# A change to a kernel

A Trainium2 kernel in raw Bass. Each change is traced through the code before it is run; then its result is given, and at the end why.

## The inputs

From the reference program:

~~~python
D_MODEL = 1024
BATCH = 1
SEQ = 1024
DEPTH = 1
D_CONV_A = D_MODEL
D_CONV_B = D_MODEL
K_SHORT = 3
K_CONF = 31
D_IN = 3 * D_CONV_A + 2 * D_CONV_B + 2 * D_MODEL
N_GROUPS = 4
EXPERTS_PER_GROUP = 8
N_EXPERTS = N_GROUPS * EXPERTS_PER_GROUP
TOP_K = 2
D_EXPERT = D_MODEL // 2
BLOCK_ROWS = 128
RMS_EPS = 1e-6
LN_EPS = 1e-5
kernel_name = "hybrid_shortconv_conformer_hmoe_block"
_drawn_inputs = setup_inputs
def setup_inputs(seed: int = 0) -> dict:
    key = jax.random.key(seed)
    ks = jax.random.split(key, 24)
    D, L = D_MODEL, DEPTH
    def nrm(k, shape, scale):
        return jax.random.normal(k, shape, jnp.float32) * scale
    return {
        "x": nrm(ks[0], (BATCH, SEQ, D), 1.0),
        "c": nrm(ks[1], (BATCH, D), 1.0),
        "w_ada": nrm(ks[2], (L, D, 6 * D), 0.5 * D ** -0.5),
        "b_ada": nrm(ks[3], (L, 6 * D), 0.02),
        "g_norm1": 1.0 + nrm(ks[4], (L, D), 0.05),
        "w_in": nrm(ks[5], (L, D, D_IN), D ** -0.5),
        "conv_a": nrm(ks[6], (L, K_SHORT, D_CONV_A), K_SHORT ** -0.5),
        "w_a_out": nrm(ks[7], (L, D_CONV_A, D), D_CONV_A ** -0.5),
        "conv_b": nrm(ks[8], (L, K_CONF, D_CONV_B), K_CONF ** -0.5),
        "b_conv_b": nrm(ks[9], (L, D_CONV_B), 0.02),
        "ln_conv_g": 1.0 + nrm(ks[10], (L, D_CONV_B), 0.05),
        "ln_conv_b": nrm(ks[11], (L, D_CONV_B), 0.02),
        "w_b_out": nrm(ks[12], (L, D_CONV_B, D), D_CONV_B ** -0.5),
        "w_o": nrm(ks[13], (L, D, D), D ** -0.5),
        "g_norm2": 1.0 + nrm(ks[14], (L, D), 0.05),
        "w_router_g": nrm(ks[15], (L, D, N_GROUPS), D ** -0.5),
        "b_router_g": nrm(ks[16], (L, N_GROUPS), 0.01),
        "w_router_e": nrm(ks[17], (L, D, N_EXPERTS), D ** -0.5),
        "b_router_e": nrm(ks[18], (L, N_EXPERTS), 0.01),
        "w_gate": nrm(ks[19], (L, N_EXPERTS, D, D_EXPERT), D ** -0.5),
        "w_up": nrm(ks[20], (L, N_EXPERTS, D, D_EXPERT), D ** -0.5),
        "w_down": nrm(ks[21], (L, N_EXPERTS, D_EXPERT, D), D_EXPERT ** -0.5),
        "g_final": 1.0 + nrm(ks[22], (D,), 0.05),
    }
def setup_inputs(seed=0):
    import zlib
    import numpy as np
    out = dict(_drawn_inputs(seed))
    spreads = {}
    factors = {'b_conv_b': 8.0,
     'ln_conv_g': 6.513,
     'ln_conv_b': 8.0,
     'g_norm2': 3.245,
     'b_router_g': 8.0,
     'b_router_e': 6.962}
    for name, (base, spread) in spreads.items():
        noise = np.random.default_rng([zlib.crc32(name.encode()), seed]).standard_normal(out[name].shape)
        drawn = base * np.exp(spread * noise) if base else spread * noise
        out[name] = __import__('jax').numpy.asarray(drawn.astype(out[name].dtype))
    for name, factor in factors.items():
        out[name] = (out[name] * factor).astype(out[name].dtype)
    return out
~~~

## The kernel

This version passes the check below. Parts that the changes do not touch are left out, as marked.

~~~python
from contextlib import ExitStack
import numpy as np
import concourse.bass as bass
from concourse import mybir
F32 = mybir.dt.float32
F32R = mybir.dt.float32r
I32 = mybir.dt.int32
ALU = mybir.AluOpType
ACT = mybir.ActivationFunctionType
AX_X = mybir.AxisListType.X
P = 128
RMS_EPS = 1e-6
# ... lines 13 to 16 left out
NK = len(KINDS)
# ... lines 18 to 21 left out
PS_SLOT = [0, 1, 2, 3, 0, 1, 2]
# ... lines 23 to 31 left out
def slab_turn(n):
    j = n - 8 * NK
    slot = j % 3
    before = [8 * NK - 4, 8 * NK - 1, 8 * NK - 2][j] if j < 3 else n - 3
    return slot, 8 * W_PER_ROUND[slot] + j // 3, before
def encoder_block(nc, x, c, w_ada, b_ada, g_norm1, w_in, conv_a, w_a_out, conv_b, b_conv_b, ln_g, ln_b,
                  w_b_out, w_o, g_norm2, w_rg, b_rg, w_re, b_re, w_gate, w_up, w_down, g_final, out):
    S, D = x.shape
    KT = D // P
    NT = S // P
    H = S // 2
    KB, KA = conv_b.shape[0], conv_a.shape[0]
    PAD_B, PAD_A = KB // 2, KA // 2
    NG = w_rg.shape[1]
    NE = w_re.shape[1]
# ... lines 47 to 49 left out
    PAIRS = 2 * S
    NBLK = PAIRS // P + NE
    NR = NG + NE
    assert D == S == 1024 and KT == 8 and NT == 8 and F == 512 and NBLK % 2 == 0
    with ExitStack() as ctx:
        base = (nc.sbuf_base + 63) // 64 * 64
        def at(name, offset, shape, dtype):
            return nc.alloc_sbuf_tensor_at(name, shape, dtype, offset=base + offset)
        T4 = 4 * D
# ... lines 59 to 61 left out
        oR = oS + 4 * T4
# ... lines 63 to 89 left out
        rows = at("rows", oR, [P, 4, D], F32)
        GT1, SH2, A2, GT2 = range(4)
# ... lines 92 to 110 left out
        rstd = small("rstd", [P, NT])
# ... lines 112 to 121 left out
        def rt(name, shape, dtype=F32):
            n = int(np.prod(shape[1:])) * 4
            t = at(name, ro[0], shape, dtype)
            ro[0] += (n + 31) // 32 * 32
            assert ro[0] <= oS + T4
            return t
        iota_g = rt("iota_g", [P, NT, NG])
# ... lines 129 to 141 stand in the diff
        cnt_e = rt("cnt_e", [NE, 1])
        cmp_nb = rt("cmp_nb", [NE, NT])
        nb_e = rt("nb_e", [NE, 1])
        nb_b = rt("nb_b", [NE, P])
        tri_i = rt("tri_i", [P, P])
        pend_e = rt("pend_e", [NE, 1])
# ... lines 148 to 159 stand in the diff
        w_tok = at("w_tok", oM + 768, [P, 2, NT], F32)
        idx_all = at("idx_all", oM + 1280, [P, NBLK + 6], I32)
# ... lines 162 to 168 left out
        NCH = 6
        C8 = 2 * D
        e_raw = at("e_raw", 0, [P, NCH, C8], F32)
        e_hi = at("e_hi", NCH * 4 * C8, [P, NCH, C8], F32R)
        e_lo = at("e_lo", 2 * NCH * 4 * C8, [P, NCH, C8], F32R)
        oX = 3 * NCH * 4 * C8
        xT_hi = at("xT_hi", oX, [P, 2, KT * P], F32R)
        xT_lo = at("xT_lo", oX + 2 * T4, [P, 2, KT * P], F32R)
        y_sb = at("y_sb", oX + 4 * T4, [P, 2, D], F32)
        xg = at("xg", oX + 6 * T4, [P, 2, D], F32)
# ... lines 179 to 184 stand in the diff
        yt_hi = at("yt_hi", NCH * 4 * C8, [P, 2, D], F32R)
        yt_lo = at("yt_lo", (NCH + 1) * 4 * C8, [P, 2, D], F32R)
# ... lines 187 to 194 stand in the diff
        def dram(name, shape, dtype=F32):
            return nc.dram_tensor(name, shape, dtype, kind="Internal").ap()
# ... lines 197 to 201 left out
        def sem(name):
            return ctx.enter_context(nc.semaphore(name))
        s_par, s_const, s_fill = sem("params_in"), sem("const_ready"), sem("const_steps")
        s_rows_in, s_g2_in, s_wr_in = sem("bias_rows_in"), sem("gfin_in"), sem("router_in")
# ... lines 206 to 219 left out
        ev2 = sem("evac_out")
        s_ma, sp_ma = sem("ma_ready"), sem("ma_spilled")
        s_m, s_mhi, s_mlo = sem("m_f32"), sem("m_hi"), sem("m_lo")
        s_bc, s_bcev = sem("rows_ps"), sem("rows_act")
        s_ohi, s_olo = sem("wo_hi"), sem("wo_lo")
        s_bk, wo_full = sem("last_out_slab_k"), [sem(f"wo_full{i}") for i in range(4)]
        pe_o, s_x1, s_ss3, s_h2 = sem("pe_o"), sem("x1_ready"), sem("ssq3"), sem("h2_ready")
        sp_x1, sp_h2, s_h2T, s_h2Tc, s_lg, s_lgev = (sem("x1_spilled"), sem("h2_spilled"), sem("h2T_ps"), sem("h2T_sb"),
                                                     sem("logits_ps"), sem("logits_sb"))
        s_exp, s_mask, s_rank, s_tab, s_pos = sem("exp_ready"), sem("mask_ready"), sem("rank_ps"), sem("tab_ready"), sem("pos_ready")
        s_e = sem("exp_in")
        s_nb, s_start, s_pend, s_cmp, s_tabp = sem("blocks_ready"), sem("starts_ps"), sem("ends_ps"), sem("ends_cmp"), sem("tab_ps")
        s_ohr, s_inv = sem("one_hot_rows"), sem("inverse_ps")
        e_full = [sem(f"expert_full{i}") for i in range(NCH)]
        gu_hi, gu_lo, gu_used = sem("gu_hi"), sem("gu_lo"), sem("gu_used")
        d_hi, d_lo, d_used = sem("down_hi"), sem("down_lo"), sem("down_used")
# ... lines 236 to 239 left out
        y_ev, y_st, h2_free, p_step, p_copy, moe_done = sem("y_evac"), sem("y_stored"), sem("h2_free"), sem("pool_step"), sem("pool_copy"), sem("moe_done")
        s_iota, s_oht, s_prev, s_yth, s_ytl, pe_t, f_add, f_norm, f_outp = (
            sem("token_iota"), sem("last_one_hots"), sem("y_prev"), sem("y_tail_hi"), sem("y_tail_lo"), sem("tail_ps"),
            sem("tail_added"), sem("tail_normed"), sem("f_out_pool"))
        f_ssq, f_out, f_st = sem("f_ssq"), sem("f_out"), sem("f_stored")
        a_free, g_free, y_free = sem("short_free"), [sem("gate_a_free"), sem("gate_b_free")], sem("y_free")
        dve_held = sem("dve_held")
        x_full = [sem(f"x_full{i}") for i in range(NT)]
        s_a1, s_hp = sem("modulation_columns"), sem("h_f32_odd")
        sp_step = sem("sync_step")
        s_msq, s_root = sem("mean_square"), sem("root")
        s_lnv, s_lnr = sem("ln_var"), sem("ln_root")
        s_lastk, s_csum, s_sqs = sem("last_slab_k"), sem("conf_sum"), sem("squares_summed")
# ... lines 253 to 266 left out
        def load_tile(sp, m, src):
            if m >= 4:
                sp.wait_ge(st_free[m % 4], m // 4)
            sp.dma_start(tile(m), src).then_inc(st_full[m % 4], 16)
        def wait_tile(eng, m):
            eng.wait_ge(st_full[m % 4], 16 * (m // 4 + 1))
# ... lines 273 to 280 left out
        WO_SLAB = NK * KT + 2 * KT
# ... lines 282 to 285 left out
        def wait_wo(eng, k):
            if k < 3:
                slot, turn, _ = slab_turn(WO_SLAB + k)
                eng.wait_ge(wr_full[slot], 16 * (turn + 1))
            elif k < KT - 1:
                eng.wait_ge(wo_full[k - 3], 16)
            else:
                wait_tile(eng, M_WO)
        @block.sync
        def _(sp):
            def held(s, value):
                sp.wait_ge(s, value)
                sp.sem_inc(sp_step, 1)
            for src, r, n in ((conv_b, 0, KB), (conv_a, ROW_CONV_A, KA), (b_conv_b, ROW_BIAS_B, 1), (ln_g, ROW_LN_G, 1),
                              (ln_b, ROW_LN_B, 1), (g_norm1, ROW_G1, 1), (b_ada[0:2], ROW_SH, 2), (c, ROW_C, 1)):
                sp.dma_start(prow[r:r + n, :], src).then_inc(s_par, 16)
            for i in range(NT):
                sp.dma_start(xn[:, i, :], x[i * P:(i + 1) * P, :]).then_inc(x_full[i], 16)
# ... lines 304 to 306 left out
            sp.dma_start(rows[0:1, :, :], b_ada[2:6].unsqueeze(0)).then_inc(s_rows_in, 16)
# ... lines 308 to 317 left out
            def load_slab(n):
                slot, _, before = slab_turn(n)
                sp.wait_ge(w_lo_done, before + 1 + CREDIT_SLAB)
# ... lines 321 to 331 left out
            for j in range(KT):
# ... lines 333 to 338 left out
                else:
                    k = j - (KT - 3)
                    slot, _, before = slab_turn(WO_SLAB + k)
                    sp.wait_ge(w_lo_done, before + 1 + CREDIT_SLAB)
                    sp.dma_start(wo_raw(k), w_o[k * P:(k + 1) * P, :]).then_inc(wr_full[slot], 16)
            for k in range(3, KT - 1):
                sp.wait_ge(pe_slab, WO_SLAB - 3 + (k - 3) // 2 + 1 + CREDIT_SLAB)
                sp.dma_start(wo_raw(k), w_o[k * P:(k + 1) * P, :]).then_inc(wo_full[k - 3], 16)
            load_tile(sp, M_G2, g_norm2.partition_broadcast(P).rearrange("p a n -> p (a n)"))
            load_tile(sp, M_WO, w_o[(KT - 1) * P:KT * P, :])
            for i in range(NT):
                load_tile(sp, M_XR + i, x[i * P:(i + 1) * P, :])
                if i == 0:
                    sp.wait_ge(pe_slab, n0 + 2 * KT + CREDIT_SLAB)
                    sp.dma_start(w_r[:, :, 0:NG], w_rg.rearrange("(k p) n -> p k n", p=P)).then_inc(s_wr_in, 16)
# ... lines 354 to 362 stand in the diff
                src = w_down[bass.ds(e, 1), 2 * q * P:2 * (q + 1) * P, :].rearrange("a (k p) n -> p (a k) n", p=P)
                sp.dma_start(e_raw[:, 4 + q, :].rearrange("p (k n) -> p k n", k=2), src).then_inc(e_full[4 + q], 16)
            def expert_of(blk):
                return sp.value_load(tab[0:1, bass.ds(blk, 1)], min_val=0, max_val=NE - 1)
            sp.wait_ge(pe_o, NT)
            for q in range(4):
# ... lines 369 to 381 stand in the diff
                        for q in range(4):
                            held(gu_lo, b * 4 + (4 + q + 1))
                            load_gu(q, e_gu)
                    with sp.If(n_blk < b + 3):
                        for q in range(4):
                            sp.wait_ge(gu_lo, b * 4 + (4 + q + 1))
                            sp.sem_inc(e_full[q], 32)
                    e_down = expert_of(b + 1)
                    for q in range(2):
                        held(d_lo, b * 2 + (q + 1))
                        load_down(q, e_down)
            sp.wait_ge(gu_lo, n_blk * 4 + 4)
            sp.wait_ge(moe_done, 1)
# ... lines 395 to 401 stand in the diff
                else:
                    sp.wait_ge(f_out, i + 1 - sum(p < i for p in POOL_TILES))
                sp.dma_start(out[i * P:(i + 1) * P, :], f_o[:, i, :]).then_inc(f_st, 16)
            sp.wait_ge(f_st, 16 * NT)
        @block.gpsimd
        def _(pool):
            g = nc.gpsimd
            steps = [0]
            def step(ins):
                steps[0] += 1
                ins.then_inc(s_fill, 1)
                pool.wait_ge(s_fill, steps[0])
            def held(s, value):
                pool.wait_ge(s, value)
# ... lines 416 to 419 left out
            step(g.affine_select(out=ident[:], in_=ident[:], compare_op=ALU.not_equal, fill=1.0, base=0,
                                 pattern=[[-1, P]], channel_multiplier=1))
            g.memset(rows[:], 0.0).then_inc(s_const, 1)
# ... lines 423 to 458 left out
            step(g.affine_select(out=tri[:], in_=ones[:], compare_op=ALU.is_gt, fill=0.0, base=0,
                                 pattern=[[1, P]], channel_multiplier=-1))
            g.iota(iota_g[:], pattern=[[0, NT], [1, NG]], base=0, channel_multiplier=0, allow_small_or_imprecise_dtypes=True)
            g.iota(iota_e[:], pattern=[[0, NT], [1, EPG]], base=0, channel_multiplier=0, allow_small_or_imprecise_dtypes=True)
            g.iota(thr[:], pattern=[[P, NT]], base=0, channel_multiplier=0, allow_small_or_imprecise_dtypes=True)
            step(g.affine_select(out=tri_i[:], in_=ones[:], compare_op=ALU.is_ge, fill=0.0, base=0,
                                 pattern=[[1, P]], channel_multiplier=-1))
# ... lines 466 to 471 stand in the diff
                pool.wait_ge(s_x1, i + 1)
                pool.dma_start(d_x1[i * P:(i + 1) * P, :], tile(M_XR + i)).then_inc(sp_x1, 16)
                pool.wait_ge(s_h2, i + 1)
                pool.dma_start(d_h2[i * P:(i + 1) * P, :], h2[:, i % 2, :]).then_inc(sp_h2, 16)
                pool.wait_ge(sp_x1, 16 * (i + 1))
                pool.sem_inc(st_free[(M_XR + i) % 4], 1)
                pool.wait_ge(sp_h2, 16 * (i + 1))
                pool.sem_inc(h2_free, 1)
            g.iota(iota_t[:], pattern=[[1, S]], base=0, channel_multiplier=0, allow_small_or_imprecise_dtypes=True).then_inc(s_iota, 1)
# ... lines 481 to 491 left out
            n_blk = pool.value_load(tab[0:1, NBLK:NBLK + 1], min_val=PAIRS // P, max_val=NBLK - 1)
# ... lines 493 to 522 left out
            for n, blk in enumerate((n_before - 1, n_before)):
                g.tensor_copy(tok_t[:, n:n + 1], idx_all[:, bass.ds(blk, 1)]).then_inc(s_oht, 1)
                pool.wait_ge(s_oht, 2 * n + 1)
                g.tensor_scalar(oh_t[n][:], iota_t[:], tok_t[:, n:n + 1], None, ALU.is_equal).then_inc(s_oht, 1)
            n_stored = pool.value_load(tab[0:1, NBLK + 4:NBLK + 5], min_val=PAIRS // P - 2, max_val=NBLK - 3)
            pool.wait_ge(y_st, n_stored * 16)
            pool.sem_inc(moe_done, 1)
# ... lines 530 to 536 stand in the diff
            def take_root(stage, i):
                act.wait_ge(s_msq, stage * NT + i + 1)
# ... lines 539 to 541 left out
            for i in range(NT):
                act.wait_ge(x_full[i], 16)
# ... lines 544 to 546 left out
                a.activation(xn[:, i, :], xn[:, i, :], ACT.Copy, scale=rstd[:, i:i + 1]).then_inc(s_xn, 1)
# ... lines 548 to 550 left out
            def split(n, slot, full, before):
                act.wait_ge(wr_full[slot], full)
                act.wait_ge(pe_slab, before)
                a.copy(w_hi[:, slot, :], w_raw[:, slot, :]).then_inc(w_hi_done, 1)
# ... lines 555 to 560 left out
            def channel(ch, last):
                for kind in range(NK):
                    name = KINDS[kind]
                    src = ps[:, PS_SLOT[kind], :]
                    n_done = ch * NK + (kind + 1 + CREDIT_SLAB)
                    if name == "conf_gate":
                        act.wait_ge(dve_evac, ch * 3 + (1 - 3 + CREDIT_DVE_EVAC))
                        act.wait_ge(pe_slab, n_done)
                        a.activation(sig_v[:], src, ACT.Sigmoid).then_inc(act_evac, 1)
                    if name == "short_c":
                        act.wait_ge(dve_evac, ch * 3 + (2 - 3 + CREDIT_DVE_EVAC))
                        act.wait_ge(pe_slab, n_done)
                        a.copy(c_sb[:], src).then_inc(act_evac, 1)
                    if last and kind == NK - 1:
                        for k in range(KT):
# ... lines 576 to 580 left out
                            a.copy(A_hi[:, k, :], tile(M_A + k)).then_inc(s_ahi, 1)
                    if name in ("gate_a", "gate_b"):
# ... lines 583 to 585 left out
                        a.activation(gate_st[:, q, :], src, ACT.Sigmoid).then_inc(act_evac, 1)
                    k2, over = (kind + 2) % NK, (kind + 2) // NK
# ... lines 588 to 594 left out
            def split2(n):
                if n < n0 + 2 * KT:
                    slot, turn, before = slab_turn(n)
# ... lines 598 to 607 left out
            def conf_hi(k):
                act.wait_ge(s_sw, k + 1)
                a.copy(B_hi[:, k, :], (s2 if k % 2 else ln_sw0)[:]).then_inc(s_bhi, 1)
            for j in range(KT):
                split2(n0 + j + 2)
                if j == 1:
                    for q in (GT1, SH2, A2, GT2):
                        act.wait_ge(s_bc, q + 1)
                        a.copy(rows[:, q, :], ps[:, 2 + q % 2, :]).then_inc(s_bcev, 1)
# ... lines 617 to 629 left out
            def wo_hi(k):
                wait_wo(act, k)
                if k < KT - 1:
                    act.wait_ge(s_bk, k + 1)
                else:
                    act.wait_ge(pe_slab, WO_SLAB + CREDIT_SLAB)
                a.copy(B_hi[:, k, :], wo_raw(k)).then_inc(s_ohi, 1)
            for j in range(KT):
# ... lines 638 to 641 left out
                a.copy(A_hi[:, j, :], s2[:]).then_inc(s_mhi, 1)
                split2(n0 + KT + j + 2)
            wo_hi(KT - 1)
            def h2_copy(i):
# ... lines 646 to 648 left out
                a.copy(s2[:], ps[:, 2, :]).then_inc(s_h2Tc, 1)
# ... lines 650 to 656 left out
            act.wait_ge(s_e, 1)
            a.activation(tg[:], tg[:], ACT.Exp).then_inc(s_exp, 1)
# ... lines 659 to 669 stand in the diff
                    act.wait_ge(d_used, before)
                a.copy(e_hi[:, 4 + q, :], e_raw[:, 4 + q, :]).then_inc(d_hi, 1)
            def x_hi(slot, value):
                act.wait_ge(t_done, value)
                a.copy(xT_hi[:, slot, :], ps[:, 2, :]).then_inc(xThi, 1)
            def h_hi(value):
                act.wait_ge(ht_ps, value)
                a.copy(hT_hi[:].rearrange("p f n -> p (f n)"), ps[:, 3, 0:F]).then_inc(ht_hi, 1)
            def gate(par, value, before):
                act.wait_ge(gu_used, value)
                if before is not None:
                    act.wait_ge(a_h, before)
                a.activation(sg[:], ps[:, par, 0:F], ACT.Sigmoid).then_inc(sgd, 1)
            for q in range(4):
                gu_split(q, 32, None)
            act.wait_ge(s_tab, 1)
            n_blk = act.value_load(tab[0:1, NBLK:NBLK + 1], min_val=PAIRS // P, max_val=NBLK - 1)
# ... lines 687 to 696 stand in the diff
                    for s in range(4):
                        b, par = quad * 4 + (1 + s), (1 + s) % 2
                        def turn():
                            x_hi(1 - par, b + 2)
                            for q in range(2):
                                gu_split(q, b * 32 + 64, b * 4 + (q + 1))
                            h_hi(b)
                            gu_split(2, b * 32 + 64, b * 4 + 3)
                            gate(par, b * 4 + 4, b)
                            gu_split(3, b * 32 + 64, b * 4 + 4)
                            for q in range(2):
                                d_split(q, b * 16 + 16, b * 2 + (q - 1))
                        if s == 0:
                            turn()
                        else:
                            with act.If(b < n_blk):
# ... lines 713 to 717 left out
            a.copy(yt_hi[:, 0, :], y_prev[:]).then_inc(s_yth, 1)
            act.wait_ge(y_ev, n_blk + CREDIT_Y)
            a.copy(yt_hi[:, 1, :], y_last[:]).then_inc(s_yth, 1)
            def normed(n):
                i = POOL_TILES[n]
                act.wait_ge(s_rstd, NT + i // 2 + 1)
                if n >= 2:
                    act.wait_ge(f_outp, n - 1)
                a.activation(f_n[:, n % 2, :], f_x[:, i, :], ACT.Copy, scale=rstd[:, i:i + 1]).then_inc(f_norm, 1)
# ... lines 727 to 729 left out
            for i in range(NT):
# ... lines 731 to 733 left out
                a.activation(f_junk[:, i % 2, :], f_x[:, i, :], ACT.Square, accum_out=ss[:, i:i + 1]).then_inc(f_ssq, 1)
# ... lines 735 to 740 left out
        def _(dve):
            v = nc.vector
            steps = [0]
            def step(ins):
                steps[0] += 1
                ins.then_inc(dv, 1)
                dve.wait_ge(dv, steps[0])
            def held(s, value):
                dve.wait_ge(s, value)
# ... lines 750 to 759 left out
            def split(slot, n_hi):
                dve.wait_ge(w_hi_done, n_hi)
                v.tensor_tensor(w_lo[:, slot, :], w_raw[:, slot, :], w_hi[:, slot, :].bitcast(F32), ALU.subtract).then_inc(w_lo_done, 1)
# ... lines 763 to 809 left out
            for k in range(KT):
# ... lines 811 to 815 left out
                v.tensor_tensor(A_lo[:, k, :], hsc[:, k % 2, :], A_hi[:, k, :].bitcast(F32), ALU.subtract).then_inc(s_hlo, 1)
# ... lines 817 to 822 left out
            def channel(ch, last):
# ... lines 824 to 828 left out
                for kind in range(NK):
                    name = KINDS[kind]
                    src = ps[:, PS_SLOT[kind], :]
# ... lines 832 to 834 left out
                    if name == "conf_value":
                        dve.wait_ge(act_evac, ch * 4 + (1 + CREDIT_ACT_EVAC))
                        dve.wait_ge(pe_slab, n_done)
                        v.tensor_tensor(glu[:, PAD_B:PAD_B + S], src, sig_v[:], ALU.mult).then_inc(dve_evac, 1)
                        dve.wait_ge(dve_evac, ch * 3 + (1 + CREDIT_DVE_EVAC))
                    if name == "short_x":
                        dve.wait_ge(act_evac, ch * 4 + (2 + CREDIT_ACT_EVAC))
                        dve.wait_ge(pe_slab, n_done)
                        v.tensor_tensor(cx[:, PAD_A:PAD_A + S], src, c_sb[:], ALU.mult).then_inc(dve_evac, 1)
# ... lines 844 to 903 left out
            def conf_lo(k):
                dve.wait_ge(s_bhi, k + 1)
                v.tensor_tensor(B_lo[:, k, :], (s2 if k % 2 else ln_sw0)[:], B_hi[:, k, :].bitcast(F32), ALU.subtract).then_inc(s_blo, 1)
# ... lines 907 to 945 left out
            def wo_lo(k):
                dve.wait_ge(s_ohi, k + 1)
                v.tensor_tensor(B_lo[:, k, :], wo_raw(k), B_hi[:, k, :].bitcast(F32), ALU.subtract).then_inc(s_olo, 1)
                dve.wait_ge(s_olo, k + 1)
            for j in range(KT):
# ... lines 951 to 972 left out
                v.tensor_tensor(A_lo[:, j, :], s2[:], A_hi[:, j, :].bitcast(F32), ALU.subtract).then_inc(s_mlo, 1)
# ... lines 974 to 976 left out
            def logits_evac(i):
                dve.wait_ge(s_lg, i + 1)
                dve.wait_ge(s_wr_in, 64)
                v.tensor_tensor(logits[:, i, :], ps[:, 3, 0:NR], b_r[:], ALU.add).then_inc(s_lgev, 1)
            for i in range(NT):
# ... lines 982 to 991 left out
                if i >= 2:
                    dve.wait_ge(h2_free, i - 1)
# ... lines 994 to 996 left out
                v.tensor_tensor(hh, hh, rows[:, SH2, :], ALU.add).then_inc(s_h2, 1)
            logits_evac(NT - 2)
            logits_evac(NT - 1)
            dve.wait_ge(s_lgev, NT)
            dve.wait_ge(s_const, 2)
            def bc(ap, shape):
                return ap.to_broadcast(shape)
# ... lines 1004 to 1013 left out
            step(v.tensor_reduce(row(0), lg, AX_X, ALU.max))
            step(v.tensor_tensor(tg[:], lg, bc(row(0).unsqueeze(2), [P, NT, NG]), ALU.subtract))
            dve.sem_inc(s_e, 1)
            dve.wait_ge(s_exp, 1)
# ... lines 1018 to 1026 stand in the diff
            step(v.tensor_reduce(row(4), le[:], AX_X, ALU.max))
            one_hot(oh_k[:, 1], le[:], row(4), iota_e[:], EPG, te[:])
            step(v.tensor_tensor(row(4), row(4), row(3), ALU.subtract))
# ... lines 1030 to 1034 left out
            for i in range(NT):
                step(v.tensor_tensor(cum[:, i + 1, :], cum[:, i, :], mask[:, i, :], ALU.add))
            dve.sem_inc(s_mask, 1)
            dve.wait_ge(s_exp, 2)
            step(v.tensor_scalar(row(6), row(5), 1.0, None, ALU.add))
# ... lines 1040 to 1063 stand in the diff
                step(v.tensor_tensor(inv_b[:, k, :, 0, :], inv_b[:, k, :, 1, :], bc(tok1[:].unsqueeze(2), [P, NT, NBLK]), ALU.mult))
                step(v.tensor_tensor(inv_b[:, k, :, 1, :], inv_b[:, k, :, 1, :], bc(w_tok[:, k, :].unsqueeze(2), [P, NT, NBLK]), ALU.mult))
                v.tensor_tensor(oh_r[:, k], bc(iota_r[:].unsqueeze(1), [P, NT, P]), bc(rowf[:, k, :].unsqueeze(2), [P, NT, P]),
                                ALU.is_equal).then_inc(s_ohr, 1)
# ... lines 1068 to 1081 stand in the diff
            step(v.scalar_tensor_tensor(tab[:, NBLK + 2:NBLK + 3], par_f[:, 0:1], -2.0, par_f[:, 1:2], ALU.mult, ALU.add))
            dve.wait_ge(s_inv, 1)
            step(v.tensor_scalar(no_row[:], ps[:, 2, 0:NBLK], 0.0, 2.0 * PAIRS, ALU.is_equal, ALU.mult))
            step(v.scalar_tensor_tensor(idx_all[:, 0:NBLK], ps[:, 2, 0:NBLK], -1.0, no_row[:], ALU.add, ALU.add))
# ... lines 1086 to 1094 stand in the diff
            def x_lo(slot, value):
                dve.wait_ge(xThi, value)
                v.tensor_tensor(xT_lo[:, slot, :], ps[:, 2, :], xT_hi[:, slot, :].bitcast(F32), ALU.subtract).then_inc(xTlo, 1)
# ... lines 1098 to 1102 left out
            def h_lo(value):
                dve.wait_ge(ht_hi, value)
                v.tensor_tensor(hT_lo[:].rearrange("p f n -> p (f n)"), ps[:, 3, 0:F],
                                hT_hi[:].rearrange("p f n -> p (f n)").bitcast(F32), ALU.subtract).then_inc(ht_lo, 1)
            def y_out(dst, blk, used):
                dve.wait_ge(d_used, used)
                v.scalar_tensor_tensor(dst, ps[:, 3, :], w_all[:, bass.ds(blk, 1)], rows[:, GT2, :], ALU.mult, ALU.mult).then_inc(y_ev, 1)
            n_blk = dve.value_load(tab[0:1, NBLK:NBLK + 1], min_val=PAIRS // P, max_val=NBLK - 1)
            for q in range(2):
                gu_split(q, q + 1)
            x_lo(0, 1)
            for q in range(2, 4):
# ... lines 1115 to 1123 stand in the diff
                with dve.If(quad * 4 + 1 < n_blk):
                    for s in range(4):
# ... lines 1126 to 1145 left out
            dve.wait_ge(d_lo, n_blk * 2)
            dve.wait_ge(y_ev, n_blk + (CREDIT_Y - 1))
            v.tensor_copy(y_prev[:], y_sb[:, bass.ds(odd, 1), :].rearrange("p a n -> p (a n)")).then_inc(s_prev, 1)
            for n, y in enumerate((y_prev, y_last)):
                if n == 1:
                    y_out(y_last[:], n_blk - 1, n_blk * 2)
                dve.wait_ge(s_yth, n + 1)
                v.tensor_tensor(yt_lo[:, n, :], y[:], yt_hi[:, n, :].bitcast(F32), ALU.subtract).then_inc(s_ytl, 1)
            def added(i):
                dve.wait_ge(pe_t, i + 1)
                dve.wait_ge(x_full[i], 32)
                v.tensor_tensor(f_x[:, i, :], ps[:, i % 4, :], f_x[:, i, :], ALU.add).then_inc(f_add, 1)
            def mean_square(p):
                pr = slice(2 * p, 2 * p + 2)
                dve.wait_ge(f_ssq, 2 * p + 2)
                v.tensor_scalar(msq[:, pr], ss[:, pr], 1.0 / D, RMS_EPS, ALU.mult, ALU.add).then_inc(s_msq, 1)
            def final(p):
# ... lines 1163 to 1167 left out
                step(v.tensor_tensor(newt[:, pr], newt[:, pr], rstd[:, pr], ALU.mult))
                step(v.tensor_scalar(newt[:, pr], newt[:, pr], -0.5, 1.5, ALU.mult, ALU.add))
                v.tensor_tensor(rstd[:, pr], rstd[:, pr], newt[:, pr], ALU.mult).then_inc(s_rstd, 1)
                dve.wait_ge(s_rstd, NT + p + 1)
# ... lines 1172 to 1178 stand in the diff
                if i >= 2 and i % 2 == 0:
                    mean_square(i // 2 - 1)
# ... lines 1181 to 1185 left out
        def _(pe):
# ... lines 1187 to 1273 left out
            for j in range(KT):
# ... lines 1275 to 1280 left out
                for k in range(KT):
# ... lines 1282 to 1287 left out
                    if j == KT - 1 and k < KT - 1:
                        last.then_inc(s_bk, 1)
                last.then_inc(pe_slab, 1)
            def h2_transpose(i):
                pe.wait_ge(s_h2, i + 1)
# ... lines 1293 to 1297 left out
            def router(i):
                pe.wait_ge(s_h2Tc, i + 1)
                pe.wait_ge(s_wr_in, 64)
                if i >= 1:
                    pe.wait_ge(s_lgev, i)
# ... lines 1303 to 1370 left out
            n_blk = pe.value_load(tab[0:1, NBLK:NBLK + 1], min_val=PAIRS // P, max_val=NBLK - 1)
# ... lines 1372 to 1431 left out
def kernel(**inputs):
# ... lines 1433 to 1446 left out
    S, D = arrays["in_x_dram"].shape
# ... lines 1448 to 1451 left out
~~~

## The check

Each version is built for the chip and then run in the instruction-level simulator with its race detector on. The run must end, and the outputs must be finite and agree with the reference within bounds. A version can fail by a data race, a semaphore race, a deadlock, NaN or inf, wrong values, a read of memory that it has not written, or a refusal by the build. The simulator fills memory that was never written with NaN and refuses most reads of bytes that still belong to an earlier tile.

## Change 1, to the kernel above

~~~diff
--- before.py
+++ after.py
@@ -129,13 +129,16 @@
         iota_e = rt("iota_e", [P, NT, EPG])
         thr = rt("thr", [P, NT])
         blk_no = rt("blk_no", [P, NBLK])
+        blk_over = rt("blk_over", [P, NBLK])
+        blk_own = rt("blk_own", [P, NBLK])
+        iota_n = rt("iota_n", [P, NT, NE])
         gsm = rt("gsm", [P, 8, NT])
         oh_g = rt("oh_g", [P, NT, NG])
         tg = rt("tg", [P, NT, NG])
         te = rt("te", [P, NT, EPG])
         le = rt("le", [P, NT, EPG])
         oh_k = rt("oh_k", [P, 2, NT, EPG])
-        big = rt("big", [P, NT, NE])
+        big = rt("big", [P, 2, NT, NE])
         e_k = rt("e_k", [P, 2, NT, NE])
         mask = rt("mask", [P, NT, NE])
         cum = rt("cum", [P, NT + 1, NE])
@@ -148,12 +151,13 @@
         cmp_b = rt("cmp_b", [NE, NBLK + 1])
         posf = rt("posf", [P, 2, NT])
         blk_i = rt("blk_i", [P, 2, NT], I32)
+        own = rt("own", [P, 2, NT])
         blkf = rt("blkf", [P, 2, NT])
         rowf = rt("rowf", [P, 2, NT])
         tok1 = rt("tok1", [P, NT])
-        inv_b = rt("inv_b", [P, 2, NT, 2, NBLK])
         oh_r = at("oh_r", oW, [P, 2, NT, P], F32)
         iota_r = rt("iota_r", [P, P])
+        inv_b = rt("inv_b", [P, 2, NT, 2, NBLK])
         no_row = rt("no_row", [P, NBLK])
         tab = at("tab", oM, [1, 64], I32)
         posi = at("posi", oM + 256, [P, 2, NT], I32)
@@ -179,6 +183,8 @@
         sg = at("sg", oX + 8 * T4, [P, F], F32)
         hid = at("hid", oX + 8 * T4 + 2048, [P, F], F32)
         assert oX + 8 * T4 + 4096 <= oR
+        park = [at("park0", (NCH + 4) * 4 * C8, [P, C8], F32), at("park1", (NCH + 5) * 4 * C8, [P, C8], F32),
+                at("park2", (2 * NCH + 5) * 4 * C8, [P, C8], F32), at("park3", oR + SH2 * T4, [P, C8], F32)]
         f_x = at("f_x", 0, [P, NT, D], F32)
         y_last = at("y_last", 4 * 4 * C8, [P, D], F32)
         y_prev = at("y_prev", 5 * 4 * C8, [P, D], F32)
@@ -187,8 +193,8 @@
         f_junk = at("f_junk", (NCH + 2) * 4 * C8, [P, 2, D], F32)
         f_n = at("f_n", (NCH + 3) * 4 * C8, [P, 2, D], F32)
         f_o = at("f_o", 2 * NCH * 4 * C8, [P, NT, D], F32)
-        iota_t = at("iota_t", oR + SH2 * T4, [P, S], F32)
-        oh_t = [at("oh_prev", oR + GT1 * T4, [P, S], F32R), at("oh_last", oR + A2 * T4, [P, S], F32R)]
+        iota_t = at("iota_t", oR + GT1 * T4, [P, S], F32)
+        oh_t = [at("oh_prev", oR + SH2 * T4, [P, S], F32R), at("oh_last", oR + A2 * T4, [P, S], F32R)]
         tok_t = at("tok_t", oM + 2688, [P, 2], F32)
         par_f = at("par_f", oM + 2720, [1, 2], F32)
         ps = ctx.enter_context(nc.psum_tensor("ps", [P, 4, S], F32))
@@ -354,9 +360,10 @@
                     sp.dma_start(w_r[:, :, NG:NR], w_re.rearrange("(k p) n -> p k n", p=P)).then_inc(s_wr_in, 16)
                     sp.dma_start(b_r[:, 0:NG], b_rg.partition_broadcast(P).rearrange("p a n -> p (a n)")).then_inc(s_wr_in, 16)
                     sp.dma_start(b_r[:, NG:NR], b_re.partition_broadcast(P).rearrange("p a n -> p (a n)")).then_inc(s_wr_in, 16)
-            def load_gu(q, e):
+            def load_gu(q, e, parked=False):
                 for part, w in ((0, w_gate), (1, w_up)):
-                    dst = e_raw[:, q, part * D:(part + 1) * D].rearrange("p (k n) -> p k n", k=2)
+                    raw = park[q] if parked else e_raw[:, q, :]
+                    dst = raw[:, part * D:(part + 1) * D].rearrange("p (k n) -> p k n", k=2)
                     src = w[bass.ds(e, 1), 2 * q * P:2 * (q + 1) * P, :].rearrange("a (p k) n -> p (a k) n", p=P)
                     sp.dma_start(dst, src).then_inc(e_full[q], 16)
             def load_down(q, e):
@@ -369,13 +376,23 @@
                 load_gu(q, 0)
             for q in range(2):
                 load_down(q, 0)
+            for q in range(2):
+                load_gu(q, 1, True)
+            sp.wait_ge(s_h2, NT)
+            load_gu(3, 1, True)
+            sp.wait_ge(s_lgev, NT)
+            sp.wait_ge(sp_h2, 16 * NT)
+            load_gu(2, 1, True)
+            for q in range(4):
+                sp.wait_ge(e_full[q], 64)
+                sp.wait_ge(gu_lo, q + 1)
+                load_gu(q, 2)
+            for q in range(2):
+                sp.wait_ge(d_lo, q + 1)
+                load_down(q, 1)
             sp.wait_ge(s_tab, 1)
-            n_blk = sp.value_load(tab[0:1, NBLK:NBLK + 1], min_val=PAIRS // P, max_val=NBLK - 1)
-            e_one = sp.value_load(tab[0:1, 1:2], min_val=0, max_val=NE - 1)
-            for q in range(4):
-                sp.wait_ge(gu_lo, q + 1)
-                load_gu(q, e_one)
-            with sp.Fori(0, NBLK) as b:
+            n_blk = sp.value_load(tab[0:1, NBLK:NBLK + 1], min_val=NE, max_val=NBLK - 1)
+            with sp.Fori(1, NBLK) as b:
                 with sp.If(b + 1 < n_blk):
                     with sp.If(b + 2 < n_blk):
                         e_gu = expert_of(b + 2)
@@ -395,7 +412,7 @@
             for i in range(NT):
                 sp.dma_start(f_x[:, i, :], d_x1[i * P:(i + 1) * P, :]).then_inc(x_full[i], 16)
             sp.wait_ge(s_oht, 4)
-            sp.dma_start(rows[:, SH2, :], g_final.partition_broadcast(P).rearrange("p a n -> p (a n)")).then_inc(s_g2_in, 16)
+            sp.dma_start(rows[:, GT1, :], g_final.partition_broadcast(P).rearrange("p a n -> p (a n)")).then_inc(s_g2_in, 16)
             for i in range(NT):
                 if i in POOL_TILES:
                     sp.wait_ge(f_outp, POOL_TILES.index(i) + 1)
@@ -466,6 +483,10 @@
             g.iota(iota_r[:], pattern=[[1, P]], base=0, channel_multiplier=0, allow_small_or_imprecise_dtypes=True)
             g.iota(tok1[:], pattern=[[P, NT]], base=1, channel_multiplier=1, allow_small_or_imprecise_dtypes=True)
             g.iota(blk_no[:], pattern=[[1, NBLK]], base=0, channel_multiplier=0, allow_small_or_imprecise_dtypes=True)
+            g.iota(blk_over[:], pattern=[[1, NBLK]], base=-NE, channel_multiplier=0, allow_small_or_imprecise_dtypes=True)
+            g.iota(iota_n[:], pattern=[[0, NT], [1, NE]], base=0, channel_multiplier=0, allow_small_or_imprecise_dtypes=True)
+            step(g.memset(blk_own[:], 0.0))
+            step(g.iota(blk_own[:, 0:NE], pattern=[[1, NE]], base=0, channel_multiplier=0, allow_small_or_imprecise_dtypes=True))
             step(g.memset(cum[:, 0, :], 0.0))
             pool.sem_inc(s_const, 1)
             for i in range(NT):
@@ -530,7 +551,7 @@
             pool.wait_ge(s_g2_in, 16)
             for n, i in enumerate(POOL_TILES):
                 pool.wait_ge(f_norm, n + 1)
-                g.tensor_tensor(f_o[:, i, :], f_n[:, n % 2, :], rows[:, SH2, :], ALU.mult).then_inc(f_outp, 1)
+                g.tensor_tensor(f_o[:, i, :], f_n[:, n % 2, :], rows[:, GT1, :], ALU.mult).then_inc(f_outp, 1)
         @block.scalar
         def _(act):
             a = nc.scalar
@@ -659,11 +680,11 @@
             act.wait_ge(s_e, 2)
             a.activation(gsm[:, 5, :], gsm[:, 4, :], ACT.Exp).then_inc(s_exp, 1)
             a.activation(act_warm[:], ident[:, 0:1], ACT.Sigmoid).then_inc(s_warm, 1)
-            def gu_split(q, full, before):
+            def gu_split(q, full, before, parked=False):
                 act.wait_ge(e_full[q], full)
                 if before is not None:
                     act.wait_ge(gu_used, before)
-                a.copy(e_hi[:, q, :], e_raw[:, q, :]).then_inc(gu_hi, 1)
+                a.copy(e_hi[:, q, :], park[q][:] if parked else e_raw[:, q, :]).then_inc(gu_hi, 1)
             def d_split(q, full, before):
                 act.wait_ge(e_full[4 + q], full)
                 if before is not None:
@@ -687,10 +708,11 @@
             x_hi(0, 1)
             x_hi(1, 2)
             for q in range(3):
-                gu_split(q, 64, q + 1)
+                gu_split(q, 64, q + 1, True)
             gate(0, 4, None)
-            gu_split(3, 64, 4)
+            gu_split(3, 64, 4, True)
             for q in range(2):
+                act.wait_ge(gu_lo, 4 + q + 1)
                 d_split(q, 16, None)
             with act.Fori(0, NBLK // 4) as quad:
                 with act.If(quad * 4 + 1 < n_blk):
@@ -1018,9 +1040,9 @@
             step(v.tensor_reduce(row(1), tg[:], AX_X, ALU.add))
             step(v.reciprocal(row(1), row(1)))
             one_hot(oh_g[:], lg, row(0), iota_g[:], NG, tg[:])
-            b4 = big[:].rearrange("p i (g e) -> p i g e", g=NG)
+            b4 = big[:, 0].rearrange("p i (g e) -> p i g e", g=NG)
             step(v.tensor_tensor(b4, lexp.rearrange("p i (g e) -> p i g e", g=NG), bc(oh_g[:].unsqueeze(3), [P, NT, NG, EPG]), ALU.mult))
-            step(v.tensor_reduce(le[:], big[:].rearrange("p i (g e) -> p i e g", g=NG), AX_X, ALU.add))
+            step(v.tensor_reduce(le[:], big[:, 0].rearrange("p i (g e) -> p i e g", g=NG), AX_X, ALU.add))
             step(v.tensor_reduce(row(3), le[:], AX_X, ALU.max))
             one_hot(oh_k[:, 0], le[:], row(3), iota_e[:], EPG, te[:])
             step(v.scalar_tensor_tensor(le[:], oh_k[:, 0], NEG, le[:], ALU.mult, ALU.add))
@@ -1040,24 +1062,32 @@
             step(v.reciprocal(row(6), row(6)))
             step(v.tensor_tensor(w_tok[:, 0, :], row(6), row(1), ALU.mult))
             step(v.tensor_tensor(w_tok[:, 1, :], w_tok[:, 0, :], row(5), ALU.mult))
+            both = [P, 2, NT, NE]
+            def of_pair(dst, per_expert):
+                step(v.tensor_tensor(big[:], e_k[:], per_expert, ALU.mult))
+                step(v.tensor_reduce(dst, big[:], AX_X, ALU.add))
+            of_pair(own[:], bc(iota_n[:].unsqueeze(1), both))
             dve.wait_ge(s_rank, 1)
             step(v.tensor_tensor(cnt_e[:], ps[0:NE, 1, 0:1], ident[0:NE, 0:1], ALU.max))
             step(v.tensor_scalar(cmp_nb[:], thr[0:NE, :], cnt_e[:, 0:1], None, ALU.is_lt))
-            step(v.tensor_reduce(nb_e[:], cmp_nb[:], AX_X, ALU.add))
+            step(v.tensor_reduce(nb_e[:], cmp_nb[:, 1:NT], AX_X, ALU.add))
             step(v.tensor_scalar(nb_b[:], ones[0:NE, :], nb_e[:, 0:1], None, ALU.mult))
             dve.sem_inc(s_nb, 1)
-            dve.wait_ge(s_start, 1)
-            step(v.tensor_copy(cum[:, 0, :], ps[:, 3, 0:NE]))
-            step(v.scalar_tensor_tensor(mask[:], bc(cum[:, 0, :].unsqueeze(1), [P, NT, NE]), float(P),
-                                        ps[:, 0, 0:NT * NE].rearrange("p (i e) -> p i e", i=NT), ALU.mult, ALU.add))
-            for k in range(2):
-                step(v.tensor_tensor(e_k[:, k], e_k[:, k], mask[:], ALU.mult))
-                step(v.tensor_reduce(posf[:, k, :], e_k[:, k], AX_X, ALU.add))
+            rank = ps[:, 0, 0:NT * NE].rearrange("p (i e) -> p i e", i=NT)
+            of_pair(posf[:], bc(rank.unsqueeze(1), both))
             step(v.tensor_copy(posi[:], posf[:]))
-            dve.wait_ge(h2_free, NT)
             step(v.tensor_scalar(blk_i[:], posi[:], P.bit_length() - 1, None, ALU.arith_shift_right))
             step(v.tensor_copy(blkf[:], blk_i[:]))
             step(v.scalar_tensor_tensor(rowf[:], blkf[:], -float(P), posf[:], ALU.mult, ALU.add))
+            dve.wait_ge(h2_free, NT)
+            dve.wait_ge(s_start, 1)
+            step(v.tensor_copy(cum[:, 0, :], ps[:, 3, 0:NE]))
+            of_pair(posf[:], bc(cum[:, 0, :].unsqueeze(1).unsqueeze(1), both))
+            step(v.tensor_tensor(posf[:], posf[:], blkf[:], ALU.add))
+            step(v.scalar_tensor_tensor(posf[:], posf[:], float(NE - 1), own[:], ALU.add, ALU.subtract))
+            step(v.tensor_scalar(blkf[:], blkf[:], 1.0, None, ALU.min))
+            step(v.tensor_tensor(posf[:], posf[:], blkf[:], ALU.mult))
+            step(v.tensor_tensor(blkf[:], posf[:], own[:], ALU.add))
             for k in range(2):
                 step(v.tensor_tensor(inv_b[:, k, :, 1, :], bc(blk_no[:].unsqueeze(1), [P, NT, NBLK]),
                                      bc(blkf[:, k, :].unsqueeze(2), [P, NT, NBLK]), ALU.is_equal))
@@ -1068,14 +1098,16 @@
                 if k == 0:
                     dve.wait_ge(s_pend, 1)
                     step(v.tensor_copy(pend_e[:], ps[0:NE, 3, H:H + 1]))
-                    step(v.tensor_scalar(cmp_b[:, 0:NBLK], blk_no[0:NE, :], pend_e[:, 0:1], None, ALU.is_ge))
+                    step(v.tensor_scalar(cmp_b[:, 0:NBLK], blk_over[0:NE, :], pend_e[:, 0:1], None, ALU.is_ge))
                     step(v.tensor_copy(cmp_b[:, NBLK:NBLK + 1], nb_e[:]))
                     dve.sem_inc(s_cmp, 1)
             dve.wait_ge(s_tabp, 1)
-            step(v.tensor_copy(tab[:, NBLK:NBLK + 1], ps[0:1, 1, H + NBLK:H + NBLK + 1]))
-            step(v.tensor_scalar(tab[:, NBLK + 1:NBLK + 2], ps[0:1, 1, H + NBLK:H + NBLK + 1], -1.0, None, ALU.add))
-            v.tensor_scalar(tab[:, 0:NBLK], ps[0:1, 1, H:H + NBLK], float(NE - 1), None, ALU.min).then_inc(s_tab, 1)
-            step(v.tensor_scalar(tab[:, NBLK + 4:NBLK + 5], ps[0:1, 1, H + NBLK:H + NBLK + 1], -2.0, None, ALU.add))
+            over = ps[0:1, 1, H + NBLK:H + NBLK + 1]
+            step(v.tensor_scalar(tab[:, NBLK:NBLK + 1], over, float(NE), None, ALU.add))
+            step(v.tensor_scalar(tab[:, NBLK + 1:NBLK + 2], over, float(NE - 1), None, ALU.add))
+            v.scalar_tensor_tensor(tab[:, 0:NBLK], ps[0:1, 1, H:H + NBLK], float(NE - 1), blk_own[0:1, :], ALU.min,
+                                   ALU.add).then_inc(s_tab, 1)
+            step(v.tensor_scalar(tab[:, NBLK + 4:NBLK + 5], over, float(NE - 2), None, ALU.add))
             step(v.tensor_scalar(tab[:, NBLK + 3:NBLK + 4], tab[:, NBLK:NBLK + 1], 1, None, ALU.arith_shift_right))
             step(v.tensor_copy(par_f[:, 0:1], tab[:, NBLK + 3:NBLK + 4]))
             step(v.tensor_copy(par_f[:, 1:2], tab[:, NBLK:NBLK + 1]))
@@ -1086,9 +1118,9 @@
             v.tensor_copy(w_all[:], ps[:, 2, NBLK:2 * NBLK]).then_inc(s_pos, 1)
             for s, n in ((hd, CREDIT_HID), (y_ev, CREDIT_Y), (y_free, CREDIT_STORE)):
                 dve.sem_inc(s, n)
-            def gu_split(q, value):
+            def gu_split(q, value, parked=False):
                 dve.wait_ge(gu_hi, value)
-                v.tensor_tensor(e_lo[:, q, :], e_raw[:, q, :], e_hi[:, q, :].bitcast(F32), ALU.subtract).then_inc(gu_lo, 1)
+                v.tensor_tensor(e_lo[:, q, :], park[q][:] if parked else e_raw[:, q, :], e_hi[:, q, :].bitcast(F32), ALU.subtract).then_inc(gu_lo, 1)
             def d_split(q, value):
                 dve.wait_ge(d_hi, value)
                 v.tensor_tensor(e_lo[:, 4 + q, :], e_raw[:, 4 + q, :], e_hi[:, 4 + q, :].bitcast(F32), ALU.subtract).then_inc(d_lo, 1)
@@ -1115,9 +1147,10 @@
                 gu_split(q, q + 1)
             x_lo(1, 2)
             for q in range(3):
-                gu_split(q, 4 + q + 1)
+                gu_split(q, 4 + q + 1, True)
             hidden(0, 1)
-            gu_split(3, 8)
+            gu_split(3, 8, True)
+            dve.wait_ge(gu_lo, 8)
             for q in range(2):
                 d_split(q, q + 1)
             with dve.Fori(0, NBLK // 4) as quad:
@@ -1172,7 +1205,7 @@
                 dve.wait_ge(s_g2_in, 16)
                 for i in (2 * p, 2 * p + 1):
                     if i not in POOL_TILES:
-                        v.scalar_tensor_tensor(f_o[:, i, :], f_x[:, i, :], rstd[:, i:i + 1], rows[:, SH2, :],
+                        v.scalar_tensor_tensor(f_o[:, i, :], f_x[:, i, :], rstd[:, i:i + 1], rows[:, GT1, :],
                                                ALU.mult, ALU.mult).then_inc(f_out, 1)
             for i in range(NT):
                 added(i)
~~~

### Trace

1. Hunks in order.
 - rt region: adds `blk_over`, `blk_own`, `iota_n`, `own`; doubles `big`; moves `inv_b` after `iota_r`.
 - `park[0..3]`: four 8 KiB buffers, over `e_hi` chunks 4 and 5, over `e_lo` chunk 5, and over rows 1 and 2.
 - `iota_t` moves to rows GT1, `oh_prev` to rows SH2.
 - sync: `load_gu(..., parked)`, early loads of experts 1 and 2, `Fori(1, NBLK)`, `n_blk` minimum NE, g_final into rows GT1.
 - pool: three new iotas and one memset; the final multiply reads GT1.
 - ScalarE: parked splits for block 1, plus a wait on `gu_lo` before `d_split`.
 - VectorE: new block numbering, `of_pair`, the table, parked splits, GT1 in `final`.

2. Space for rt. With `NT=8, NE=32, NBLK=16+32=48`, growth per partition is: `blk_over` 192, `blk_own` 192, `iota_n` 1024, `big` 1024, `own` 64, or 2496 bytes. `rt` asserts `ro[0] <= oS + T4`. The start of `ro[0]` is in left-out lines, so the total cannot be formed. Moving `inv_b` changes what the tail overlays, and this is likewise not visible.

3. Park addresses. C8=2048 floats, so a chunk is 8192 B. `e_raw` is chunks 0..5, `e_hi` 6..11, `e_lo` 12..17. `park0` at (6+4)=10 is `e_hi[4]`; `park1` at 11 is `e_hi[5]`; `park2` at (12+5)=17 is `e_lo[5]`; `park3` at `oR + 1*T4` spans 8192 B, rows SH2 and A2. GT2 (index 3) is at `oR+3*T4` and stays intact, which `y_out` needs. GT1 (row 0) is free for `iota_t`.

4. Does the ScalarE `d_split` overwrite `park0` or `park1` too early? `d_split(0)` writes `e_hi[4]`=park0. The DVE `gu_split(0, 5, True)` reads park0 and makes `gu_lo` 5; ScalarE waits `gu_lo >= 4+0+1 = 5`. For q=1 it waits 6, the end of the park1 read. ScalarE's own copies of park0/park1 come earlier in its queue, and `gu_lo` 5 implies `gu_hi` 5. Both close.
 DVE `d_split(1)` writes `e_lo[5]`=park2. The park2 readers are the ScalarE copy (`gu_hi` 7) and DVE `gu_split(2,7,True)`; `dve.wait_ge(gu_lo, 8)` covers both.

5. Does this create a cycle? ScalarE: splits 0-2, `gate(0)`, `gu_split(3)`, then `gu_lo` 5. DVE: splits 0-2, `hidden(0,1)`, `gu_split(3,8)`, wait 8, then `d_split(q, q+1)` waiting `d_hi`. DVE needs `gu_hi` 8, given before ScalarE reaches its `gu_lo` wait. `hidden` needs the gate and `gu_used`, produced by PE for block 0 from gate/up alone. No cycle there.

6. Sync order. After `load_down(q,0)`, park0 and park1 are loaded. Are those bytes dead? The e_* loads follow `sp.wait_ge(pe_o, NT)`, when the output projection has finished. The tail tiles are at `oS`/`h2` positions; `oS` is in a left-out line. park2 waits for `s_lgev` NT and `sp_h2` 16*NT, covering h2, its DMA reads and the router. park3 waits `s_h2 >= NT`: the last DVE write `hh + rows[:, SH2, :]` is the last rows reader of SH2, and A2 is read before it. That closes park3 for those readers.
 `s_lgev` NT comes from `logits_evac(NT-1)`; `sp_h2` from the pool. Neither depends on sync's later work.

7. Semaphore counts on `e_full[q]`. First load: two DMAs, 32. Parked loads: +32, giving 64. Then `sp.wait_ge(e_full[q], 64)`, and the third pair brings 96. ScalarE's waits are 32, 64, then `b*32+64` in the loop; for b=1, 96. Could 32 be met by the parked increments while the first DMAs are still landing?
 The first `load_gu(q,0)` and `load_gu(q,1,True)` share `e_full[q]`, and sync holds nothing between them. ScalarE `gu_split(q, 32, None)` waits `e_full[q] >= 32`. Four DMAs in flight can each add up to 16 in per-engine steps. The Trainium skill (DMA page) says that two DMAs in flight sharing one semaphore let an earlier threshold pass before the earlier data has landed.

8. Follow it for q=0. Sync issues gate0(q=0), up0(q=0), then q=1..3, down 0,1, then `load_gu(0, 1, True)`, all without a wait on `e_full[0]`. Printed lines between are only `load_down(q, 0)` and `for q in range(2): load_gu(q, 1, True)`. ScalarE's wait of 32 can be met by, for example, 16 of gate0, 8 of up0 and 8 of the parked gate. Before the change, the next `load_gu` waited `gu_lo >= q+1`, which follows the ScalarE split and hence the 32 wait; that wait is gone for the parked pairs. Issue order on sync does not order completion.
 For q=3, `sp.wait_ge(s_h2, NT)` stands between, and for q=2 also `s_lgev` and `sp_h2`; neither orders the first `e_full` DMAs.

9. Could a simulator regard same-queue DMAs as ordered? The DMA page says completion is not FIFO per issuing engine. Two DMAs of one pair share the semaphore as well, but there the wait asks for the full 32, so no ambiguity exists. The new case has a wait of 32 while 64 may be outstanding, a wait that different increments can meet. ScalarE reaches `gu_split(q,32)` after the router's `s_exp` work, well after the first loads in time, yet no semaphore says so. `s_tab` or `gu_lo` do not help either: `gu_lo` is after this split.

10. Third loads: `sp.wait_ge(e_full[q], 64)` and `gu_lo >= q+1` come before the load of expert 2, so the 64 wait in ScalarE could meet only the first four increments, unless ScalarE has not passed 64 when the third pair adds. A threshold already fully reached before that pair is issued is unambiguous. The same explicit wait for 64 shows care at this level but not at 32.
 `load_down(q,1)` waits `d_lo >= q+1`, which follows the ScalarE 16 wait. Closed.

11. Numbering. `nb_e` now sums thresholds 128.. upwards, so it is ceil(cnt/128)-1, or 0. Block 0 of expert e is e; later ones are `NE + start + blk - 1`: `(start + blk + 31 - own)*min(blk,1) + own` = start+blk+31 for blk≥1. Correct. `tab` is 0..31 from min(count,31)+own: for j<32, `blk_over` is negative, `pend_e` ≥0, count 0, giving j; beyond, own is 0. `over` is the sum of `nb_e`, at most 15 or so, so `n_blk` ≤ 47 = `NBLK-1`. Experts 0, 1, 2 match the hard-coded loads.
 `of_pair(rank)` reads PSUM as one operand with `e_k` in SBUF, legal. Ranks are taken before `s_start`, using `s_rank` 1; the left-out PE part fills bank contents.

12. Loop trips. Sync b=1: `expert_of(3)`, waits `gu_lo` 1*4+4+q+1 = 9+q, `load_gu`; down block 2 waits `d_lo` 2+q+1. For b=0 the original body loaded block 2's expert after `gu_lo` 5+q, when block 1's splits had freed `e_raw`; now `e_raw` is free from `gu_lo` q+1. Consistent. n_blk ≥ 32 keeps block 2 real.

13. Tail: `iota_t` in GT1 is written by the pool after `h2_free` steps; GT1's reader is the x1 computation, before `s_x1`, so it is dead. `oh_prev` in SH2 is written after the expert loop, when park3 has been read. g_final to GT1 waits `s_oht` 4. These close.

14. Weighing. Numbering, park lifetimes and loop trips hold. The fault forecast is the shared `e_full[q]`: gate/up loads of expert 0 and of parked expert 1 are outstanding together while ScalarE waits for 32, so the wait can be met by increments of different DMAs. It exists on every schedule as an unordered pair, and it is met first, before any table is used. Unseen rt space is a smaller risk.

Verdict before the run: it fails with a semaphore race (chance of passing: 12 in 100).

### Result

The version failed with a semaphore race.

~~~text
SemaphoreRace: Activation (I-1636) waits for semaphore $190 expert_full0 >= 32, which can be met by SP (I-494) (incremented it to 16), SP (I-495) (incremented it to 32) and also by SP (I-504) (incremented it to 48), SP (I-505) (incremented it to 64): on hardware the wait may pass after either.
~~~

## Trying a fix

Steps 7 and 8 found this: `expert_full0` is `e_full[0]`, I-494 and I-495 load expert 0 (to 16 and 32), I-504 and I-505 expert 1 (to 48 and 64), and I-1636 waits for 32. Every parked pair needs a wait for 32 first, `q` 1 to 3 included.

~~~diff
--- before.py
+++ after.py
@@ -362,4 +362,6 @@
                     sp.dma_start(b_r[:, NG:NR], b_re.partition_broadcast(P).rearrange("p a n -> p (a n)")).then_inc(s_wr_in, 16)
             def load_gu(q, e, parked=False):
+                if parked:
+                    sp.wait_ge(e_full[q], 32)
                 for part, w in ((0, w_gate), (1, w_up)):
                     raw = park[q] if parked else e_raw[:, q, :]
~~~

Sync now issues a parked pair only after both expert 0 DMAs of that `q` have reached 32, so the increments to 48 and 64 follow all that ScalarE's wait counts. The wait for 64 already separates the third pair. No count or size changes, and the new wait depends only on issued DMAs, so no cycle arises. What remains is a race over the park bytes, whose earlier users are partly in left-out lines, or a second fault in the tail. Chance of passing: 77 in 100.

The patched version passed the check.

The pass confirms the fault and the repair in simulation, though the patched version was not run on a chip. It cures the fault, because every parked pair starts after its chunk's first pair has landed. It gives up the overlap of those two pairs, and sync waits there before it issues anything later. Separate semaphores for the parked loads, in `load_gu` and ScalarE's `gu_split`, would keep that overlap, provided that the kernel has semaphores to spare for them, that sync's wait for 64 is dropped or moves to them, and that the later counts on `e_full[q]` are lowered by 32.

## Why change 1 failed

A threshold is safe from an uncounted increment when that increment is ordered after the wait, or after the increments that the wait counted. The Trainium skill's DMA page supports this: of two DMAs in flight on one semaphore, the later can fill the count before the earlier has landed. Before the change, `sp.wait_ge(gu_lo, q + 1)` gave that order. A chip could copy stale `e_raw` bytes.

The trace in hindsight. The forecast was right, and by the real cause. Steps 7 and 8 decided it. Step 7's "sync holds nothing between them" fits q=0 and 1 only. Step 8 corrects it, since `s_h2` stands before the parked pair of q=3, and `s_lgev` and `sp_h2` as well before that of q=2.

The counts recompute: 2496 bytes of growth, `park2` at chunk 17, `gu_lo` 5 and 6, 96 for b=1. The run reached simulation, so the assert on space that step 2 left open holds, and the patched version keeps that layout and passes. Steps 2, 5, 6, 11 and 13 rested partly on left-out lines, such as PE's work and the readers of GT1 and `oS`.

To carry over. When a prefetch is moved ahead of the consumer's wait for an earlier DMA on the same semaphore, check that something holds its issue until that wait has passed or its count has been reached. If not, wait for the earlier count before issuing the prefetch, or give the prefetch a semaphore of its own.
